# A change to a kernel

A Trainium2 kernel in raw Bass. Each change is traced through the code before it is run; then its result is given, and at the end why.

## The inputs

From the reference program:

~~~python
D_MODEL = 1024
BATCH = 1
SEQ = 512
DEPTH = 2
N_MIXERS = 2
N_SSD_LAYERS = (DEPTH + 1) // 2
N_HGRN_LAYERS = DEPTH // 2
SSD_EXPAND = 2
SSD_D_INNER = SSD_EXPAND * D_MODEL
SSD_HEAD_DIM = 64
SSD_N_HEADS = SSD_D_INNER // SSD_HEAD_DIM
SSD_N_GROUPS = 4
SSD_HEADS_PER_GROUP = SSD_N_HEADS // SSD_N_GROUPS
SSD_D_STATE = 128
SSD_CONV_WIDTH = 4
SSD_CHUNK = 128
SSD_BC_DIM = SSD_N_GROUPS * SSD_D_STATE
SSD_CONV_DIM = SSD_D_INNER + 2 * SSD_BC_DIM
SSD_IN_DIM = SSD_D_INNER + SSD_CONV_DIM + SSD_N_HEADS
HGRN_EXPAND = 128
HGRN_N_HEADS = D_MODEL // HGRN_EXPAND
HGRN_HEAD_V = D_MODEL // HGRN_N_HEADS
HGRN_CHUNK = 64
HGRN_IN_DIM = 4 * D_MODEL
D_FF = 4 * D_MODEL
PLE_DIM = 256
DEEPNORM_ALPHA = (2.0 * DEPTH) ** 0.25
DEEPNORM_BETA = (8.0 * DEPTH) ** -0.25
LN_EPS = 1e-5
RMS_EPS = 1e-5
DEPTH_2 = 1
N_MEM = 256
MIX_WIDTH = D_MODEL
MEM_HEADS = 4
MEM_WIDTH = MIX_WIDTH // 4
MEM_HEAD_DIM = MEM_WIDTH // MEM_HEADS
MAIN_WIDTH = MIX_WIDTH - MEM_WIDTH
MLA_HEADS = 12
def setup_inputs(seed=0):
    out = dict(first_inputs(seed))
    for name, value in second_inputs(seed + 1).items():
        if name != "x":
            out[name + "_2"] = value
    return out
def setup_inputs(seed=0):
    import zlib
    import numpy as np
    out = dict(_drawn_inputs(seed))
    spreads = {}
    factors = {'ssd_conv_b': 6.378,
     'ssd_d': 8.0,
     'ssd_norm_w': 8.0,
     'hgrn_norm_w': 8.0,
     'norm_g_l0_2': 8.0,
     'q_norm_g_l0_2': 8.0,
     'kv_norm_g_l0_2': 8.0,
     'mem_norm_g_l0_2': 8.0,
     'final_norm_g_2': 2.785}
    for name, (base, spread) in spreads.items():
        noise = np.random.default_rng([zlib.crc32(name.encode()), seed]).standard_normal(out[name].shape)
        drawn = base * np.exp(spread * noise) if base else spread * noise
        out[name] = __import__('jax').numpy.asarray(drawn.astype(out[name].dtype))
    for name, factor in factors.items():
        out[name] = (out[name] * factor).astype(out[name].dtype)
    return out
~~~

## The kernel

This version passes the check below. Parts that the changes do not touch are left out, as marked.

~~~python
from contextlib import ExitStack
import numpy as np
import concourse.bass as bass
from concourse import mybir
ALU = mybir.AluOpType
ACT = mybir.ActivationFunctionType
AX = mybir.AxisListType
F32 = mybir.dt.float32
I32 = mybir.dt.int32
F32R = mybir.dt.float32r
ds = bass.ds
P = 128
T = 512
NT = T // P
# ... lines 15 to 30 left out
S_HPG = S_HEADS // S_GROUPS
# ... lines 32 to 44 left out
Q_LORA, KV_LORA, ROPE = 384, 256, 32
HR = ROPE // 2
NOPE, V_HEAD = 64, 64
QK = NOPE + ROPE
# ... lines 49 to 51 left out
A_SCALE = 1.0 / float(np.sqrt(QK))
# ... lines 53 to 81 left out
class Banks:
    def __init__(self):
        self.before = [0] * 8
        self.table = {}
    def stage(self, stage, uses, turns=1):
# ... lines 87 to 93 left out
        for b in range(8):
            self.before[b] += per[b] * turns
    def at(self, stage, name, i=0):
# ... lines 97 to 100 left out
def build(nc, x, p, cst, par_a, par_b, w_ssd, w_dt, dt_bias, a_log, d_skip, w_ssd_out, w_hgrn, w_hgrn_out,
          ln_g, ln_b, w_mlp1, w_mlp2, w_gate, w_proj, mem, pos, w_mla, w_uq, w_ukv, w_mem, w_mla_out, fin_g, out):
    with ExitStack() as ctx:
# ... lines 104 to 234 left out
        q_tok = carve(NT, A_HEADS * QK)
        k_tok = carve(NT, A_HEADS * QK)
# ... lines 237 to 243 left out
        kT_hi, kT_lo = part("kT_hi", 18944, 2, T), part("kT_lo", 19968, 2, T)
# ... lines 245 to 247 left out
        hq, hk = [heads_flat[:, n * 2 * NT * QK:(n + 1) * 2 * NT * QK].rearrange("p (a t q) -> p a t q", a=2, t=NT) for n in range(2)]
# ... lines 249 to 257 left out
        turns = carve(NT, HR)
# ... lines 259 to 268 left out
        uq_hi, uq_lo = part("uq_hi", 4608, KQ, A_HEADS * QK), part("uq_lo", 8064, KQ, A_HEADS * QK)
# ... lines 270 to 282 left out
        bank_full = [sem(f"bank_full{b}") for b in range(8)]
# ... lines 284 to 297 left out
        def sig(name):
            if name not in named:
                named[name] = sem(name)
            return named[name]
# ... lines 302 to 313 left out
        def norm_banks(stage, first=4):
# ... lines 315 to 330 left out
        banks.stage("hgrn", [(n, b) for n, b in (("q", 0), ("f", 1), ("vg0", 2), ("vg1", 3))]
                    + [(("lev", n), 4 + n % 2) for n in range(LEVELS + 1)]
                    + [("kt", 6), (("st", 0), 7), (("st", 1), 6), (("st", 2), 7), ("o", 6), ("ot", 7)], H_HEADS)
# ... lines 334 to 351 left out
        def head_banks(name=lambda *n: n, turns=True, scores=True):
            return [(name("next_s", t), t) for t in range(NT) if scores] + ([(name("qt"), 5), (name("kt"), 4)] if turns else []) \
                + [(name("pt", t), 6 + t % 2) for t in range(NT)] + [(name("o"), 4)]
        for h in range(M_HEADS):
            banks.stage(f"mem{h}", head_banks(turns=h >= 2))
        banks.stage("heads", [u for par in range(2) for u in head_banks(lambda *n, par=par: (par,) + n)], A_HEADS // 2 - 1)
        banks.stage("last_head0", head_banks(turns=False))
        banks.stage("last_head1", head_banks(turns=False, scores=False))
# ... lines 360 to 373 left out
        def slot_of(stage, n=0):
# ... lines 375 to 381 left out
        def landed(pe, stage, n=0, i=0, per=0):
            u = unit0[stage] + n
            pe.wait_ge(units_landed[u % 2], LAND * (u // 2 + 1) + i * (LAND * (per // 2)))
        def wait_taken(eng, stage, name, i=0):
            b, n = banks.at(stage, name, i)
            eng.wait_ge(bank_free[b], n + 1)
        def wait_full(eng, stage, name, i=0):
# ... lines 389 to 391 left out
        def wait_filled_before(eng, stage, name, i=0):
# ... lines 393 to 399 left out
        def _(sp):
# ... lines 401 to 446 left out
            for dst, src in ((dbias, dt_bias), (aneg, a_log), (dskip, d_skip)):
                sp.dma_start(dst, src.partition_broadcast(P)).then_inc(ssd_small_in, 16)
# ... lines 449 to 488 left out
            def load_proj(stage, i):
                s, done = slot_free(stage)
                dst = s[:, 0:KP * D].rearrange("p (k n) -> p k n", k=KP)
                src = w_proj[i].rearrange("(k p) n -> p k n", p=P)
                for c in range(4):
                    sp.dma_start(dst[:, :, c * 256:(c + 1) * 256], src[:, :, c * 256:(c + 1) * 256]).then_inc(done, 16)
# ... lines 495 to 526 left out
            for name, w, nk, width in (("uq", w_uq, KQ, A_HEADS * QK), ("ukv", w_ukv, KKV, A_HEADS * 2 * NOPE)):
                s, done = slot_free(name)
                dst = s[:, 0:nk * width].rearrange("p (k n) -> p k n", k=nk)
                src = w.rearrange("(k p) n -> p k n", p=P)
                q = width // 4
                for c in range(4):
                    sp.dma_start(dst[:, :, c * q:(c + 1) * q], src[:, :, c * q:(c + 1) * q]).then_inc(done, 16)
# ... lines 534 to 540 left out
        def _(pe):
            def claim(stage, name, i=0):
                b, n = banks.at(stage, name, i)
                if not isinstance(n, int) or n > 0:
                    pe.wait_ge(bank_free[b], n)
                return b
            def turn(b, cols, src, kp=P, mp=P):
                return pe.transpose(psum[0:mp, b, cols:cols + kp], src, con[0:kp, C_ID:C_ID + kp])
            def turn_rows(stage, src, t, wait_sem, n, hs=range(2)):
                pe.wait_ge(wait_sem, n)
                for h in hs:
                    b = claim(stage, (t, h))
                    for c in range(4):
                        m = turn(b, c * P, src[:, t, (4 * h + c) * P:(4 * h + c + 1) * P])
# ... lines 555 to 574 left out
            for t in range(NT):
                pe.wait_ge(x_in[t], 16)
                for h in range(2):
                    b = claim("start", ("x", t, h))
                    for c in range(4):
                        m = turn(b, c * P, x_rows[:, t, (4 * h + c) * P:(4 * h + c + 1) * P])
# ... lines 581 to 591 left out
            turn(b, 0, s_par[0:A_ROWS, 0, :], A_ROWS).then_inc(bank_full[b], 1)
            b = claim("start", "par_b")
            turn(b, 0, s_par[0:B_ROWS, 1, :], B_ROWS).then_inc(bank_full[b], 1)
# ... lines 595 to 613 left out
            def y_turn(stage, g):
                for c in range(NT):
                    pe.wait_ge(sig("y_normed"), g * NT + c + 1)
                    b = claim(stage, ("yt", c))
                    for k in range(4):
                        m = turn(b, k * P, xr[:, c, k * P:(k + 1) * P])
                    m.then_inc(bank_full[b], 1)
            def ssd_group(g):
# ... lines 622 to 639 left out
                def x_turn(mm_):
                    pe.wait_ge(sig("conv_silu"), g * 6 + (3 + mm_))
                    b = claim(stage, ("xt", mm_))
                    for t in range(NT):
                        m = turn(b, t * P, cv[:, (mm_ + 2) % 3, t * P:(t + 1) * P])
# ... lines 645 to 680 left out
                for t in range(NT):
                    m = turn(b, t * P, BT[:, t * P:(t + 1) * P])
# ... lines 683 to 719 left out
            def turn_p():
                pe.wait_ge(p_in, 16 * DEPTH)
                for i in range(DEPTH):
                    for k in range(KP):
                        b = claim("p_turn", ("p", i, k))
                        for t in range(NT):
                            m = turn(b, t * P, s_p[i][:, t, k * P:(k + 1) * P])
# ... lines 727 to 932 left out
            def hgrn_turn(h):
                wait_taken(pe, "hgrn", "o", h)
                b = claim("hgrn", "ot", h)
                for c in range(NT):
                    m = turn(b, c * P, o_s[:, c, :])
# ... lines 938 to 942 left out
            def hgrn_core(par, i, first=False, last=False):
                h = 2 * i + par
                nxt = (1 - par, i + par)
                def turn_keys():
                    pe.wait_ge(sig("kend_ready"), h + 1)
                    b = claim("hgrn", "kt", h)
                    for c in range(NT):
                        m = turn(b, c * P, kend[:, c * P:(c + 1) * P])
# ... lines 951 to 975 left out
                wait_taken(pe, "hgrn", "kt", h)
# ... lines 977 to 1012 left out
            def mem_turn(m_):
                pe.wait_ge(sig("mem_normed"), m_ + 1)
                for h in range(2):
                    b = claim("memT", (m_, h))
                    for c in range(4):
                        m = turn(b, c * P, mem_tok[:, m_, (4 * h + c) * P:(4 * h + c + 1) * P])
                    m.then_inc(bank_full[b], 1)
            gate_tile(1, 1, 0)
            mem_turn(0)
            gate_tile(1, 1, 1)
            mem_turn(1)
            gate_tile(1, 1, 2)
            gate_tile(1, 1, 3)
            norms[0] += 1
            def mla_turn(t):
                turn_rows("norm_mla", rn, t, norm_ready, NT * 2 * DEPTH + t + 1)
            mla_turn(0)
            mla_turn(1)
            for m_ in range(MT):
                for h in range(2):
                    wait_taken(pe, "memT", (m_, h))
            landed(pe, "mem")
            w = as_k(slot_of("mem"))
            for c in range(2):
                b = claim("memkv", ("k", c))
                for k in range(KD):
                    m = pe.matmul(psum[:, b, 0:NMEM], w[:, k, c * P:(c + 1) * P], memT[:, k, :], **first_and_last(k, KD))
                    if c == 0 and k == 0:
                        m.then_inc(units_begun, 1)
                m.then_inc(bank_full[b], 1)
            mla_turn(2)
            for m_ in range(MT):
                b = claim("memkv", ("v", m_))
                for k in range(KD):
                    m = pe.matmul(psum[:, b, 0:MEM_W], memT[:, k, m_ * P:(m_ + 1) * P], w[:, k, MEM_W:2 * MEM_W],
                                  **first_and_last(k, KD))
                m.then_inc(bank_full[b], 1)
            mla_turn(3)
            def by_tokens(stage, n, width, name, **results):
                times_parts(stage, n, lambda t, k: (m_hi[:, k, t * P:(t + 1) * P], f_lo[:, k, t * P:(t + 1) * P],
                                                    w_hi[:, k, 0:width], w_lo[:, k, 0:width]),
                            lambda t: (stage, name(t)), width=width, **results)
            for t in range(NT):
                for h in range(2):
                    wait_taken(pe, "norm_mla", (t, h))
                by_tokens("cq", 0, Q_LORA, lambda t: t, cs=(t,), begins=t == 0, ends=t == NT - 1)
            for t in range(NT):
                by_tokens("ckv", 0, KV_LORA + ROPE, lambda t: t, cs=(t,), begins=t == 0, ends=t == NT - 1)
            times_parts("qm", 0, lambda c, k: (w_hi[:, k, c * P:(c + 1) * P], w_lo[:, k, c * P:(c + 1) * P], m_hi[:, k, :], f_lo[:, k, :]),
                        lambda c: ("qm", c), cs=range(2))
            def lora_turn(stage, name, src, nk, t):
                wait_taken(pe, name, t)
                b = claim(stage, t)
                for c in range(nk):
                    m = turn(b, c * P, src[:, t, c * P:(c + 1) * P])
                m.then_inc(bank_full[b], 1)
            lora_turn("loraq", "cq", cq_n, KQ, 0)
            lora_turn("loraq", "cq", cq_n, KQ, 1)
            by_tokens("mgate", 0, HALF, lambda t: (0, t))
            lora_turn("loraq", "cq", cq_n, KQ, 2)
            lora_turn("loraq", "cq", cq_n, KQ, 3)
            for t in range(NT):
                by_tokens("mgate", 1, HALF, lambda t: (1, t), cs=(t,), begins=t == 0, ends=t == NT - 1)
            for t in range(NT):
                lora_turn("lorakv", "ckv", ckv_n, KKV, t)
            def from_lora(stage, left, right, nk, cols, n, t):
                b = claim(stage, (n, t))
                tokens, taken = slice(t * P, (t + 1) * P), slice(n * cols, (n + 1) * cols)
                for k in range(nk):
                    if n == 0 and t == 0:
                        pe.wait_ge(sig(f"{stage}_low"), k + 1)
                    m = passes(psum[:, b, 0:cols], (left[0][:, k, tokens], left[1][:, k, tokens]),
                               (right[0][:, k, taken], right[1][:, k, taken]), k == 0, k == nk - 1)
                    if n == 0 and t == 0 and k == 0:
                        m.then_inc(units_begun, 1)
                m.then_inc(bank_full[b], 1)
            def q_rows(n, t):
                from_lora("uq", (cqT_hi, cqT_lo), (uq_hi, uq_lo), KQ, Q_LORA, n, t)
            def kv_rows(n, t):
                from_lora("ukv", (ckvT_hi, ckvT_lo), (ukv_hi, ukv_lo), KKV, HALF, n, t)
            def mem_scores(h, t, b):
                r0 = M_HEAD * (h % 2)
                return pe.matmul(psum[:, b, 0:NMEM], qmT[r0:r0 + M_HEAD, h // 2, t * P:(t + 1) * P],
                                 kmT[r0:r0 + M_HEAD, h // 2, :], start=True, stop=True)
            def main_scores(par, t, b):
                tokens = slice(t * P, (t + 1) * P)
                return passes(psum[:, b, :], (qT_hi[0:QK, par, tokens], qT_lo[0:QK, par, tokens]),
                              (kT_hi[0:QK, par, :], kT_lo[0:QK, par, :]), True, True)
            def turn_head(stage, name, i, par, nth):
                pe.wait_ge(sig("head_rows"), nth + 1)
                for src, n in ((hq, "qt"), (hk, "kt")):
                    b = claim(stage, name(n), i)
                    for t in range(NT):
                        m = turn(b, t * P, src[:, par, t, :], P, QK)
                    m.then_inc(bank_full[b], 1)
            def weigh(stage, name, i, nk, values, next_scores=None, turn_next=None, before=None, beside=None):
                for t in range(NT + 1):
                    if t < NT:
                        if next_scores:
                            bs = claim(stage, name("next_s", t), i)
                        else:
                            wait_taken(pe, before, ("next_s", t))
                        b = claim(stage, name("pt", t), i)
# ... lines 1116 to 1125 stand in the diff
                        wait_taken(pe, stage, name("pt", t - 1), i)
                        b = claim(stage, name("o"), i) if t == 1 else banks.at(stage, name("o"))[0]
                        for c in range(nk):
                            m = pe.matmul(psum[:, b, (t - 1) * V_HEAD:t * V_HEAD], probT[:, (t - 1) % 2, c * P:(c + 1) * P],
                                          values(c), **first_and_last(c, nk))
                        m.then_inc(sig("tile_weighed") if t < NT else bank_full[b], 1)
            for t in range(NT):
                wait_taken(pe, "loraq", t)
            for n in range(3):
                for t in range(NT):
                    q_rows(n, t)
            for c in range(2):
                wait_taken(pe, "memkv", ("k", c))
                wait_taken(pe, "memkv", ("v", c))
                wait_taken(pe, "qm", c)
            for t in range(NT):
                b = claim("first_scores", ("next_s", t))
                mem_scores(0, t, b).then_inc(bank_full[b], 1)
            for t in range(NT):
                wait_taken(pe, "lorakv", t)
            for t in range(NT):
                kv_rows(0, t)
            for h in range(M_HEADS):
                stage = f"mem{h}"
                weigh(stage, lambda *n: n, 0, MT, lambda c: v_mem[:, c, h * M_HEAD:(h + 1) * M_HEAD],
                      (lambda t, b: mem_scores(h + 1, t, b)) if h + 1 < M_HEADS else (lambda t, b: main_scores(0, t, b)),
                      (lambda: turn_head(stage, lambda n: (n,), 0, h - 2, h - 2)) if h >= 2 else None,
                      beside=None if h >= 2 else lambda t: kv_rows(1 + h, t) if t < NT else None)
            def two_heads(i):
                for par in range(2):
                    h = 2 * i + par
                    weigh("heads", lambda *n: (par,) + n, i, NT,
                          lambda c: v_tok[:, c, ds(h * V_HEAD, V_HEAD) if not isinstance(h, int) else slice(h * V_HEAD, (h + 1) * V_HEAD)],
                          lambda t, b: main_scores(1 - par, t, b),
                          lambda: turn_head("heads", lambda n: (par, n), i, par, h + 2))
            two_heads(0)
            with pe.Fori(0, A_HEADS // 2 - 2) as i:
                two_heads(i + 1)
            for n in ("qt", "kt"):
                wait_taken(pe, "heads", (1, n), A_HEADS // 2 - 2)
            def branch_turn(k):
                pe.wait_ge(sig("branch_gated"), heads_in(k))
                b = claim("branchT", k)
                for t in range(NT):
                    m = turn(b, t * P, branch[:, t, k * P:(k + 1) * P])
                m.then_inc(bank_full[b], 1)
            def mla_out(h, t, ks):
                tokens = slice(t * P, (t + 1) * P)
                b = claim("mla_out", (h, t)) if ks[0] == out_slices[0] else banks.at("mla_out", (h, t))[0]
                for k in ks:
                    wait_taken(pe, "branchT", k)
                    if h == 0:
                        pe.wait_ge(sig("out_low"), KD)
                    elif t == 0:
                        pe.wait_ge(sig("out_low"), KD + out_slices.index(k) + 1)
                    m = passes(psum[:, b, :], (m_hi[:, k, tokens], branch_lo[:, k, tokens]),
                               (out_his[h][:, k, :], out_los[h][:, k, :]), k == out_slices[0], k == out_slices[-1])
                if ks[-1] == out_slices[-1]:
                    m.then_inc(bank_full[b], 1)
            def beside_first(t):
                if t < NT:
                    branch_turn(out_slices[t])
            def beside_last(t):
                if t < 3:
                    branch_turn(out_slices[4 + t])
                if t == 0:
                    mla_out(0, 0, (6, 7))
                    mla_out(0, 1, (6, 7))
                elif t == 1:
                    mla_out(0, 2, (6, 7))
                    mla_out(0, 0, (0,))
                    mla_out(0, 1, (0,))
                elif t == 2:
                    mla_out(0, 3, (6, 7, 0))
                    mla_out(0, 2, (0,))
                else:
                    for n in range(NT):
                        mla_out(0, n, (t - 2,))
            for par in range(2):
                h = A_HEADS - 2 + par
                weigh(f"last_head{par}", lambda *n: n, 0, NT, lambda c: v_tok[:, c, h * V_HEAD:(h + 1) * V_HEAD],
                      None if par else lambda t, b: main_scores(1, t, b), before="last_head0",
                      beside=beside_last if par else beside_first)
            for t in range(NT):
                mla_out(0, t, (3,))
            branch_turn(5)
            for t in range(NT):
                mla_out(0, t, (4,))
            for t in range(NT):
                mla_out(0, t, (5,))
            for t in range(NT):
                mla_out(1, t, out_slices)
        @block.scalar
        def _(act):
            def full(stage, name, i=0):
                return wait_full(act, stage, name, i)
            def turned_out(stage, t, gain=None, bias=None, name=lambda t, h: (t, h), half=0):
                b = full(stage, name(t, half))
                if gain is None:
                    act.copy(fT[:, 0:4, t * P:(t + 1) * P], by_block(psum[:, b, :])).then_inc(bank_free[b], 1)
                    return
                for c in range(4):
                    k = 4 * half + c
                    src, dst, g = psum[:, b, c * P:(c + 1) * P], fT[:, k, t * P:(t + 1) * P], col_b[:, gain + k:gain + k + 1]
                    if bias is None:
                        m = act.mul(dst, src, g)
                    else:
                        m = act.activation(dst, src, ACT.Identity, scale=g, bias=col_b[:, bias + k:bias + k + 1])
                m.then_inc(bank_free[b], 1)
            for t in range(NT):
                for h in range(2):
                    b = full("start", ("x", t, h))
                    act.copy(in_hi[:, 4 * h:4 * h + 4, t * P:(t + 1) * P], by_block(psum[:, b, :])).then_inc(sig("x_high"), 1)
                if t == NT - 2:
                    act.wait_ge(sig("wdt_in"), 16)
                    act.wait_ge(sig("wdt_cleared"), 1)
                    act.copy(wdt_hi[:, :, DT_ROW:P], wdt).then_inc(sig("wdt_high"), 1)
            def ssd_high(g, unit):
# ... lines 1244 to 1721 left out
            for k in range(KQ):
                act.mul(uq_hi[:, k, :], slot_of("uq")[:, k * (A_HEADS * QK):(k + 1) * (A_HEADS * QK)],
# ... lines 1724 to 1740 left out
            def kv_rows(n, t):
                b = full("ukv", (n, t))
                kv = psum[:, b, :].rearrange("p (h s d) -> p h s d", h=4, s=2)
                k4 = k_tok[:, t, n * 4 * QK:(n + 1) * 4 * QK].rearrange("p (h d) -> p h d", h=4)
# ... lines 1745 to 1747 left out
            def exp(nth, par, t, width, scale):
                act.wait_ge(sig("max_ready"), nth * NT + (t + 1))
                act.activation(prob[:, t % 2, 0:width], psum[:, t, 0:width], ACT.Exp, scale=scale,
                               bias=smx[:, par, 1, t:t + 1], accum_out=smx[:, par, 2, t:t + 1]).then_inc(bank_free[t], 1)
            def softmax(stage, name, i, nth, par, this, nxt, turns, beside=None):
                def prob_turned(t):
# ... lines 1754 to 1756 left out
                    else:
                        act.wait_ge(sig("tile_weighed"), nth * (NT - 1) + (t - 1))
# ... lines 1759 to 1763 left out
                if turns:
                    b = full(stage, name("kt"), i)
                    act.copy(kT_hi[0:QK, par, :], psum[0:QK, b, :]).then_inc(sig("head_high"), 1)
                exp(nth, par, 2, *this)
                if turns:
                    b = full(stage, name("qt"), i)
                    act.copy(qT_hi[0:QK, par, :], psum[0:QK, b, :]).then_inc(sig("head_high"), 1)
# ... lines 1771 to 1773 left out
                exp(nth, par, 3, *this)
                also(2)
                if nxt:
                    full(stage, name("pt", 2), i)
                    exp(nth + 1, 1 - par, 0, *nxt)
                prob_turned(3)
                also(3)
                if nxt:
                    exp(nth + 1, 1 - par, 1, *nxt)
# ... lines 1783 to 1802 left out
            def two_heads(i, beside=None):
                for par in range(2):
                    softmax("heads", lambda *n, par=par: (par,) + n, i, 2 * i + (par + M_HEADS), par, of_main, of_main, True,
# ... lines 1806 to 1820 left out
        def _(dve):
            def full(stage, name, i=0):
                return wait_full(dve, stage, name, i)
            def turned_out(stage, t, gain=None, bias=None, name=lambda t, h: (t, h)):
# ... lines 1825 to 1828 left out
                for c in range(4, 8):
                    src, dst = psum[:, b, (c - 4) * P:(c - 3) * P], fT[:, c, t * P:(t + 1) * P]
                    m = dve.tensor_scalar(dst, src, col_b[:, gain + c:gain + c + 1],
# ... lines 1832 to 1910 left out
            def ssd_group(g):
# ... lines 1912 to 1926 left out
                def x_dt(m):
                    wait_taken(dve, stage, ("xt", m))
                    dst = xdt[:, :, m * P:(m + 1) * P].rearrange("p t (h d) -> p t h d", h=2)
                    src = xr[:, :, m * P:(m + 1) * P].rearrange("p t (h d) -> p t h d", h=2)
                    h = g * S_HPG + 2 * m
                    dve.tensor_tensor(dst, src, dt_all[:, :, h:h + 2].unsqueeze(3)
                                      .broadcast_to([P, NT, 2, S_P]), ALU.mult).then_inc(sig("xdt_ready"), 1)
                heads = slice(g * S_HPG, (g + 1) * S_HPG)
# ... lines 1935 to 1968 left out
                for c in range(NT - 1):
                    if c:
                        dve.tensor_tensor(by_head(prev[:, c, :], S_HPG), by_head(prev[:, c - 1, :], S_HPG),
                                          edec[:, c, heads].unsqueeze(2).broadcast_to([P, S_HPG, S_P]), ALU.mult)
# ... lines 1973 to 1984 left out
                for c in range(NT):
# ... lines 1986 to 1989 left out
                    if c:
                        b = full(stage, ("yo", c))
                        dve.tensor_tensor(by_head(yoff, S_HPG), by_head(psum[:, b, :], S_HPG),
                                          ecs[:, c, heads].unsqueeze(2).broadcast_to([P, S_HPG, S_P]), ALU.mult)\
# ... lines 1994 to 2028 left out
            def half_stats(src, t, h):
                return dve.bn_stats(st6[:, t, h, :], src[:, h * HALF:(h + 1) * HALF])
            def stats(src, t, eps, centred, hs=range(2)):
                for h in hs:
                    half_stats(src, t, h)
# ... lines 2034 to 2040 left out
            def norm(t, src, dst, eps, centred, gain=None):
                n = NT * norms[0] + t + 1
                stats(src, t, eps, centred, hs=(1,)).then_inc(var_ready, 1)
# ... lines 2044 to 2046 left out
                if centred:
                    return dve.tensor_scalar(dst, src, mv[:, t, 0:1], ms[:, t, 2:3], ALU.subtract, ALU.mult)
                if gain is None:
                    return dve.tensor_scalar(dst, src, ms[:, t, 2:3], None, ALU.mult)
                return dve.scalar_tensor_tensor(dst, src, ms[:, t, 2:3], gain, ALU.mult, ALU.mult)
# ... lines 2052 to 2276 left out
            def head_core(par, h, first=False, splits=True, last=False):
                def keys_turned():
                    b = full("hgrn", "kt", h)
# ... lines 2280 to 2381 left out
            for dst, quarter in ((sinn, 0.0), (cosn, 0.25)):
                dve.tensor_scalar(turns, ang, 1.0 / TWO_PI, quarter, ALU.mult, ALU.add)
                dve.drain()
                dve.tensor_scalar(turns, turns, MAGIC, None, ALU.add)
                dve.drain()
                dve.tensor_scalar(turns, turns, -MAGIC, None, ALU.add)
                dve.drain()
                dve.scalar_tensor_tensor(dst, turns, -PI_A, ang, ALU.mult, ALU.add)
                dve.drain()
                dve.scalar_tensor_tensor(dst, turns, -PI_B, dst, ALU.mult, ALU.add)
                dve.drain()
                dve.scalar_tensor_tensor(dst, turns, -PI_C, dst, ALU.mult, ALU.add)
# ... lines 2394 to 2414 left out
                dve.bn_aggr(r[:, 6:8], r[:, 0:6])
                dve.drain()
                dve.scalar_tensor_tensor(r[:, 7:8], r[:, 6:7], r[:, 6:7], r[:, 7:8], ALU.mult, ALU.add)
                dve.drain()
                dve.tensor_scalar(r[:, 8:9], r[:, 7:8], EPS, None, ALU.add).then_inc(sig(f"{name}_ms"), 1)
                if s:
                    m = rotate(psum[:, b, width:width + HR], psum[:, b, width + HR:width + ROPE],
                               krope[:, t, 0:HR], krope[:, t, HR:ROPE], cosn[:, t, :], sinn[:, t, :], HR)
                    m.then_inc(sig("krope_ready"), 1)
                dve.wait_ge(sig(f"{name}_root"), t + 1)
                dve.reciprocal(r[:, 10:11], r[:, 9:10])
                dve.drain()
                dve.tensor_scalar(dst[:, t, :], psum[:, b, 0:width], r[:, 10:11], None, ALU.mult).then_inc(bank_free[b], 1)
            def lora_low(stage, hi, lo, nk, t):
                dve.wait_ge(sig(f"{stage}_high"), t + 1)
                b = banks.at(stage, t)[0]
                tokens = slice(t * P, (t + 1) * P)
                dve.tensor_tensor(lo[:, :, tokens], by_block(psum[:, b, 0:nk * P], nk), hi[:, :, tokens].bitcast(F32),
                                  ALU.subtract).then_inc(bank_free[b], 1)
            def unit_low(name, hi, lo, nk, width, gain):
                for k in range(nk):
                    dve.wait_ge(sig(f"{name}_high"), k + 1)
                    dve.scalar_tensor_tensor(lo[:, k, :], slot_of(name)[:, k * width:(k + 1) * width], col_b[:, gain + k:gain + k + 1],
                                             hi[:, k, :].bitcast(F32), ALU.mult, ALU.subtract).then_inc(sig(f"{name}_low"), 1)
            for t in range(3):
                lora_rows("cq", 0, Q_LORA, cq_n, t)
            gained_low("ckv", 0, KV_LORA + ROPE)
            lora_rows("cq", 0, Q_LORA, cq_n, 3)
            dve.wait_ge(sig("trig_ready"), 1)
            for t in range(3):
                lora_rows("ckv", 1, KV_LORA, ckv_n, t)
            gained_low("qm", 0, MEM_W)
            lora_rows("ckv", 1, KV_LORA, ckv_n, 3)
            gained_low("mgate", 0, HALF, range(KD - 1))
            lora_low("loraq", cqT_hi, cqT_lo, KQ, 0)
            lora_low("loraq", cqT_hi, cqT_lo, KQ, 1)
            gained_low("mgate", 0, HALF, (KD - 1,))
            gained_low("mgate", 1, HALF, range(KD - 1))
            lora_low("loraq", cqT_hi, cqT_lo, KQ, 2)
            lora_low("loraq", cqT_hi, cqT_lo, KQ, 3)
            gained_low("mgate", 1, HALF, (KD - 1,))
            def kv_rows(n, t):
                b = full("ukv", (n, t))
                kv = psum[:, b, :].rearrange("p (h s d) -> p h s d", h=4, s=2)
                k4 = k_tok[:, t, n * 4 * QK:(n + 1) * 4 * QK].rearrange("p (h d) -> p h d", h=4)
                dve.tensor_copy(k4[:, :, 0:NOPE], kv[:, :, 0, :])
                dve.tensor_copy(v_tok[:, t, n * 256:(n + 1) * 256].rearrange("p (h d) -> p h d", h=4), kv[:, :, 1, :])\
                    .then_inc(bank_free[b], 1)
            def rope_rows(n, t):
                wait_taken(dve, "uq", (n, t))
                q3 = q_tok[:, t, n * Q_LORA:(n + 1) * Q_LORA].rearrange("p (h d) -> p h d", h=4)
                x1, x2 = q3[:, :, NOPE:NOPE + HR], q3[:, :, NOPE + HR:QK]
                bc = [v[:, t, :].unsqueeze(1).broadcast_to([P, 4, HR]) for v in (cosn, sinn)]
                rotate(x1, x2, x1, x2, bc[0], bc[1], 4 * HR).then_inc(sig("q_roped"), 1)
                dve.drain()
            unit_low("uq", uq_hi, uq_lo, KQ, A_HEADS * QK, B_QG)
            for t in range(NT):
                lora_low("lorakv", ckvT_hi, ckvT_lo, KKV, t)
            for t in range(NT):
                rope_rows(0, t)
            unit_low("ukv", ukv_hi, ukv_lo, KKV, A_HEADS * 2 * NOPE, B_KG)
            for n in range(1, 3):
                for t in range(NT):
                    rope_rows(n, t)
            def row_max(stage, name, i, par, t, width, scale):
                b = full(stage, name("next_s", t), i)
                dve.tensor_reduce(smx[:, par, 0, t:t + 1], psum[:, b, 0:width], AX.X, ALU.max)
                dve.drain()
                dve.tensor_scalar(smx[:, par, 1, t:t + 1], smx[:, par, 0, t:t + 1], -scale, None, ALU.mult)\
                    .then_inc(sig("max_ready"), 1)
            def softmax(stage, name, i, nth, par, width, nxt, turns, col, beside=None):
                def prob_turned(t):
                    b = full(stage, name("pt", t), i)
                    weighed = nth * (NT - 1) + (0 if t == 0 else t - 1)
                    if not isinstance(weighed, int) or weighed > 0:
                        dve.wait_ge(sig("tile_weighed"), weighed)
                    dve.tensor_copy(probT[:, t % 2, 0:width], psum[:, b, 0:width]).then_inc(bank_free[b], 1)
                prob_turned(0)
                def head_low(which, nth_high, hi, lo):
                    b = banks.at(stage, name(which), i)[0]
# ... lines 2495 to 2505 stand in the diff
                        prob_turned(2)
                        if turns:
                            head_low("qt", 2, qT_hi, qT_lo)
                b = full(stage, name("o"), i)
                dve.reciprocal(smx[:, par, 3, :], smx[:, par, 2, :])
                dve.drain()
                dve.tensor_tensor(branch[:, :, col], psum[:, b, 0:NT * V_HEAD].rearrange("p (t d) -> p t d", t=NT),
                                  smx[:, par, 3, :].unsqueeze(2).broadcast_to([P, NT, V_HEAD]), ALU.mult)\
                    .then_inc(bank_free[b], 1)
            of_mem, of_main = (NMEM, M_SCALE), (T, A_SCALE)
            for t in range(NT):
                row_max("first_scores", lambda *n: n, 0, 0, t, *of_mem)
            kv_rows(0, 0)
            kv_rows(0, 2)
            def out_low(h, k):
                dve.wait_ge(sig("out_high"), KD * h + out_slices.index(k) + 1)
                dve.tensor_tensor(out_los[h][:, k, :], as_k(slot_of("mla_out", h))[:, k, :], out_his[h][:, k, :].bitcast(F32),
                                  ALU.subtract).then_inc(sig("out_low"), 1)
            def branch_low(k):
                dve.wait_ge(sig("branch_high"), out_slices.index(k) + 1)
                b = banks.at("branchT", k)[0]
                dve.tensor_tensor(branch_lo[:, k, :], psum[:, b, :], m_hi[:, k, :].bitcast(F32), ALU.subtract).then_inc(bank_free[b], 1)
            def beside_mem(h):
                def beside(t):
                    if h >= 2 and t < 2:
                        out_low(0, out_slices[2 * (h - 2) + t])
                    elif h < 2 and t % 2 == 0:
                        kv_rows(1 + h, t)
                return beside
            for h in range(M_HEADS):
                c0 = A_HEADS * V_HEAD + h * V_HEAD
                softmax(f"mem{h}", lambda *n: n, 0, h, h % 2, NMEM, of_mem if h + 1 < M_HEADS else of_main, h >= 2,
                        slice(c0, c0 + V_HEAD), beside_mem(h))
            def two_heads(i, beside=None):
                for par in range(2):
                    first = i * (2 * V_HEAD) + par * V_HEAD
                    softmax("heads", lambda *n, par=par: (par,) + n, i, 2 * i + (par + M_HEADS), par, T, of_main, True,
                            slice(first, first + V_HEAD) if isinstance(first, int) else ds(first, V_HEAD),
                            beside and beside(M_HEADS + par))
            two_heads(0, beside_mem)
            with dve.Fori(0, A_HEADS // 2 - 2) as i:
                two_heads(i + 1)
            dve.wait_ge(sig("head_rows"), A_HEADS)
            for par in range(2):
                h = A_HEADS - 2 + par
                softmax(f"last_head{par}", lambda *n: n, 0, M_HEADS + h, par, T, None if par else of_main, False,
                        slice(h * V_HEAD, (h + 1) * V_HEAD),
                        lambda t: branch_low(out_slices[4 * par + t]) if t < 4 - par else None)
            branch_low(5)
            for k in out_slices:
                out_low(1, k)
            dve.wait_ge(gb_in, 16 * 9)
            for h in range(NHALF):
                dve.drain()
                for t in range(NT):
                    if h == 1:
                        half_stats(rn[:, t, :], t, 0)
                    b = full("mla_out", (h, t))
                    cols = slice(h * HALF, (h + 1) * HALF)
                    dve.tensor_tensor(rn[:, t, cols], res[:, t, cols], psum[:, b, :], ALU.add).then_inc(bank_free[b], 1)
                    if h == 1:
                        dve.drain()
                        norm(t, rn[:, t, :], res[:, t, :], EPS, False, gb[:, 0, :]).then_inc(sig("out_ready"), 1)
        @block.gpsimd
        def _(pool):
            pool.wait_ge(ssd_small_in, 48)
            pool.wait_ge(sig("decays"), 1)
            with pool.Fori(0, S_GROUPS) as g:
                for m in range(4):
                    pool.wait_ge(sig("xdt_ready"), g * 4 + (m + 1))
                    def heads(ap):
                        return ap[:, :, m * P:(m + 1) * P].rearrange("p t (h d) -> p t h d", h=2)
                    pool.tensor_tensor(heads(xw), heads(xdt), decay_end[:, :, ds(g * S_HPG + 2 * m, 2)].unsqueeze(3)
                                       .broadcast_to([P, NT, 2, S_P]), ALU.mult).then_inc(sig("xw_ready"), 1)
                    pool.tensor_tensor(heads(xr), heads(xr), dskip[:, ds(g * S_HPG + 2 * m, 2)].unsqueeze(1).unsqueeze(3)
                                       .broadcast_to([P, NT, 2, S_P]), ALU.mult).then_inc(sig("xD_ready"), 1)
            def load_gb(n, g, b=None):
                pool.dma_start(gb[:, 0, :], g.partition_broadcast(P)).then_inc(gb_in, 16)
                if b is not None:
                    pool.dma_start(gb[:, 1, :], b.partition_broadcast(P)).then_inc(gb_in, 16)
# ... lines 2586 to 2614 left out
            for t in range(NT):
                pool.wait_ge(sig("krope_ready"), t + 1)
                k3 = k_tok[:, t, :].rearrange("p (h d) -> p h d", h=A_HEADS)
                pool.tensor_copy(k3[:, :, NOPE:QK], krope[:, t, :].unsqueeze(1).broadcast_to([P, A_HEADS, ROPE]))\
# ... lines 2619 to 2623 left out
            def head_rows(par, h):
                cols = slice(h * QK, (h + 1) * QK) if isinstance(h, int) else ds(h * QK, QK)
                pool.tensor_copy(hq[:, par, :, :], q_tok[:, :, cols]).then_inc(sig("hq_copied"), 1)
                pool.tensor_copy(hk[:, par, :, :], k_tok[:, :, cols]).then_inc(sig("head_rows"), 1)
# ... lines 2628 to 2631 left out
            head_rows(0, 0)
            head_rows(1, 1)
# ... lines 2634 to 2636 left out
            for h in range(M_HEADS):
                if h >= 2:
                    wait_full(pool, f"mem{h}", ("kt",))
                    head_rows(h % 2, h)
# ... lines 2641 to 2646 left out
            with pool.Fori(0, A_HEADS // 2 - 2) as i:
                for par in range(2):
                    wait_full(pool, "heads", (par, "kt"), i)
                    head_rows(par, 2 * i + (par + 4))
                    gated("heads", (par, "o"), i, ds(i * (2 * V_HEAD) + par * V_HEAD, V_HEAD))
            for h in range(A_HEADS - 4, A_HEADS):
                col = slice(h * V_HEAD, (h + 1) * V_HEAD)
                if h < A_HEADS - 2:
                    gated("heads", (h % 2, "o"), A_HEADS // 2 - 2, col)
# ... lines 2656 to 2681 left out
~~~

## The check

Each version is built for the chip and then run in the instruction-level simulator with its race detector on. The run must end, and the outputs must be finite and agree with the reference within bounds. A version can fail by a data race, a semaphore race, a deadlock, NaN or inf, wrong values, a read of memory that it has not written, or a refusal by the build. The simulator fills memory that was never written with NaN and refuses most reads of bytes that still belong to an earlier tile.

## Change 1, to the kernel above

~~~diff
--- before.py
+++ after.py
@@ -1116,10 +1116,10 @@
                         for c in range(nk):
                             m = turn(b, c * P, prob[:, t % 2, c * P:(c + 1) * P])
                         m.then_inc(bank_full[b], 1)
+                        if next_scores:
+                            next_scores(t, bs).then_inc(bank_full[bs], 1)
                         if t == 0 and turn_next:
                             turn_next()
-                        if next_scores:
-                            next_scores(t, bs).then_inc(bank_full[bs], 1)
                     if beside:
                         beside(t)
                     if t > 0:
@@ -2495,11 +2495,11 @@
                     dve.wait_ge(sig("head_high"), 2 * (nth - 2) + nth_high)
                     dve.tensor_tensor(lo[0:QK, par, :], psum[0:QK, b, :], hi[0:QK, par, :].bitcast(F32), ALU.subtract)\
                         .then_inc(bank_free[b], 1)
-                if turns:
-                    head_low("kt", 1, kT_hi, kT_lo)
                 for t in range(NT):
                     if nxt:
                         row_max(stage, name, i, 1 - par, t, *nxt)
+                    if turns and t == 0:
+                        head_low("kt", 1, kT_hi, kT_lo)
                     if beside:
                         beside(t)
                     if t == 1:
~~~

### Trace

1. The diff.
 - PE `weigh`: `next_scores(t, bs)` now precedes `turn_next()` at t = 0. It touches bank 0 (`next_s` 0), banks 4/5 (`kt`/`qt`), and the reads of `qT_hi/lo` and `kT_hi/lo`.
 - DVE `softmax`: `head_low("kt", ...)` moves from before the t loop to after `row_max` of t = 0. It touches bank 4, `kT_lo`, `smx`, `max_ready` and `head_high`.

2. Banks. `head_banks` gives `next_s` t to bank t, `qt` to 5, `kt` to 4, `pt` 0 and 2 to 6, `pt` 1 and 3 to 7, and `o` to 4. `claim` waits for `bank_free[b]` to reach the number of earlier uses. Inside `turn_head`, the claims of `kt` and `qt` therefore wait for the previous uses of banks 4 and 5.

3. Could the DVE move deadlock? `row_max` t = 0 needs `next_s` 0 full. PE now issues that before the turn, and it depends only on `bs` and the `pt` 0 claim. `claim(stage, name("o"), i) if t == 1` needs bank 4 freed by `head_low("kt")`. That needs `next_s` 0, already issued, and `head_high`, whose ACT copy needs the `kt` turn issued at t = 0. The turn's claim of bank 4 needs the previous stage's `o` freed by DVE's branch multiply, which is earlier in DVE order. No cycle appears in the printed lines.

4. Increment order. `bank_full[0]`, `bank_full[4]` and `bank_full[5]` are separate semaphores, and each bank keeps its own order of uses. `head_low("kt")` is still ahead of `head_low("qt")`, so its 2*(nth-2)+1 and +2 thresholds on `head_high` keep their order. Closed.

5. Who writes what the moved matmul reads? In `mem2`, the turn is for par 0: ACT writes `kT_hi`/`qT_hi` par 0 and DVE writes `kT_lo`/`qT_lo` par 0. In `mem3`, `next_scores` is `main_scores(0, t, b)`, which hands `qT_lo[0:QK, 0, tokens]` and `kT_lo[0:QK, 0, :]` to `passes`. The pattern repeats: heads par 0 reads par 1, written in the stage before, and heads par 1 reads par 0.

6. What ordered `qT_lo` before the change? At t = 0 of `mem3`, `turn_next()` ran first. Its `claim` of `qt` waited for `bank_free[5]` to count `mem2`'s release, made by `head_low("qt", 2, qT_hi, qT_lo)`. Its `claim` of `kt` waited for bank 4, including `mem2`'s `o` release, later still on DVE. Both now stand after the t = 0 scores.

7. Which waits remain before `mem3`'s t = 0 scores?
 - `claim` of `next_s` 0: bank 0, freed by `exp(nth + 1, 1 - par, 0)` on ACT, issued during `mem2`. It waits for `max_ready` at nth*4+1 with nth = 3, i.e. 13, produced by DVE's `row_max` at t = 0 of `mem2`'s loop.
 - `claim` of `pt` 0: bank 6, last freed by `mem2`'s `prob_turned(2)`.
 - The tail of `mem2`'s `weigh` (t = 4): `pt` 3 taken by ACT.

8. DVE order in `mem2`: `row_max` 0, `head_low("kt")`, `row_max` 1, `prob_turned(2)`, `head_low("qt")`, `row_max` 2, `row_max` 3, then `o`. The bank 6 release is by `prob_turned(2)`, after the `kt` low but before the `qt` low. So `kT_lo` is covered even at its new place, while `qT_lo` is not.

9. Could ACT carry the missing edge? ACT's last printed need from DVE in `mem2` is `exp(nth + 1, 1 - par, 1)` with `max_ready` 14, from `row_max` 1, also before `head_low("qt")`. Nothing there waits on `row_max` 2 or 3. `tile_weighed` is raised by PE, so it orders DVE after PE and not the reverse. The `head_rows` wait is inside `turn_head`, now later. The body of ACT's `also` is left out. The hi halves are covered: ACT copies `qT_hi` before `exp(nth, par, 3)`, and the Trainium skill's queue-depth notes call ACT a strict FIFO.

10. Trips. At t = 1 of `mem3`, the turn has already claimed bank 5, so only t = 0 is exposed. `heads` i = 0 par 0 reads `qT_lo` par 1 with the same hole, as does every `two_heads` trip (i = 1, middle, last) for both parities. `last_head0` has no turn, but `wait_taken(pe, "heads", (1, n), A_HEADS // 2 - 2)` for `qt` and `kt` stands before it. That closes it.

11. Does the new PE order make a write-after-read problem? `turn_head` for par follows `main_scores(1 - par)`. The earlier `main_scores(par)` reads belong to the previous stage, ahead of these turns on PE, whose matmuls complete in order according to the Trainium skill's TensorE page. ACT and DVE overwrite par only after `full` of `kt`/`qt`. Closed.

12. Weighing. No deadlock or semaphore fault was found. The t = 0 score matmul reads `qT_lo` of the other parity with no wait reaching DVE's `head_low("qt")` write, first in `mem3`. Wrong values would depend on timing, whereas the missing order exists on any schedule. The forecast is a data race in SBUF on `qT_lo`, between the PE read and the DVE write.

Verdict before the run: it fails with a data race (chance of passing: 6 in 100).

### Result

The version failed with a data race.

~~~text
RaceCondition: Single-core race (core 0)
READ(qT_lo_77) without proper synchronization with prior op WRITE(qT_lo_77) which is DVE instruction #1779, but this READ is only synchronized with DVE instructions through #1778.
Prior Instruction I-15289 : DVE TensorTensor wait:S[head_high]>=2 out=[dt.float32r@qT_lo_77_set:[[1024, 96], [1, 512]]] in=[dt.float32@psum_set+2560:[[4096, 96], [1, 512]], dt.float32@qT_hi_76_set:[[1024, 96], [1, 512]]] op=AluOpType.subtract  update:S[bank_free5]++1
Current Instruction I-8421 :  PE Matmult out=[dt.float32@psum_set:[[4096, 128], [1, 512]]] in=[dt.float32r@kT_hi_78_set:[[1024, 96], [1, 512]], dt.float32r@qT_lo_77_set:[[1024, 96], [1, 128]]] start_tensor_calc=False stop_tensor_calc=True tile_size=(128, 128) tile_position=(0, 0)  update:S[bank_full0]++1
~~~

## Trying a fix

Steps 6 to 8 found it. DVE #1779 writes `qT_lo`, reads psum+2560 (bank 5) after `head_high>=2`: `mem2`'s `head_low("qt")`. PE's bank 0 score matmul knows DVE through #1778, likely the bank 6 release. An early wait at `qt`'s `bank_free[5]` count restores the edge.

~~~diff
--- before.py
+++ after.py
@@ -1118,4 +1118,6 @@
                         m.then_inc(bank_full[b], 1)
                         if next_scores:
+                            if t == 0 and turn_next:
+                                claim(stage, name("qt"), i)
                             next_scores(t, bs).then_inc(bank_full[bs], 1)
                         if t == 0 and turn_next:
~~~

`claim` only waits, so repeating it before `turn_head` leaves every count alone. It covers `mem3` and both parities of `two_heads`; the awaited release belongs to the previous head, so no cycle arises. That release also follows the `kT_lo` write on DVE. The scores still precede the turn and `row_max` still precedes the low part. The remaining risk is a hidden race in a left-out line, such as ACT's `also`. Chance of passing: 90 in 100.

The patched version passed the check.

The run confirms that the early `claim` of `qt` closes the reported race and ends without deadlock; the patched version was not run on a chip. The patch cures the fault, since the awaited increment is that of the writing subtract itself. "the awaited release belongs to the previous head" fails for `mem2`: `mem1` turns no head, and the scores issued in `mem2` are `mem_scores`, which read neither `qT_lo` nor `kT_lo`, so they gain an unneeded wait. Placing the `qt` low before `prob_turned(2)` is another place, not run.

## Why change 1 failed

A read on another engine needs a wait that covers the write; the message and the code give this rule. Before change 1, the `qt` claim inside `turn_next()` stood ahead of the scores and supplied that wait, as a side effect of protecting the bank. The `kt` claim beside it covered the write too, since the `o` release of bank 4 comes later on DVE.

A chip could meet this fault. The Trainium skill's architecture page calls unsynced concurrent access to one memory a real hazard. PE could read `qT_lo` before it is written, depending on timing (not run).

The trace in hindsight. The forecast before the first run was right. Steps 6 to 8 decided it and hold. Recounted: `max_ready` is 4 from `first_scores`, 8 more from `mem0` and `mem1`, then 1 from `mem2`, so 13; step 9's 14 is `row_max` 1.

Step 9 left the body of ACT's `also` open. The message settles that doubt, since PE's knowledge of DVE falls one instruction short of the write. Step 10's further places, the trips of `two_heads`, are not named by the message and were not run alone; the patched version restores the wait there as well. Step 3's finding of no deadlock rested on printed lines; the patched version keeps the DVE move and ends.

To carry over. When a consumer is moved ahead of a bank claim, check whether that claim's `bank_free` wait was also the only order for an SBUF buffer written by the instruction that frees the bank, or by an earlier one that the same release covers.
